# A change to a kernel

A Trainium2 kernel in Tile. Each change is traced through the code before it is run; then its result is given, and at the end why.

## The inputs

From the reference program:

~~~python
D_MODEL = 1024
BATCH = 1
SEQ = 512
DEPTH = 2
HEAD_DIM = 64
SB_HEADS = 4
MLA_HEADS = 4
RWKV_HEADS = 8
SB_WIDTH = SB_HEADS * HEAD_DIM
MLA_WIDTH = MLA_HEADS * HEAD_DIM
RWKV_WIDTH = RWKV_HEADS * HEAD_DIM
MIX_WIDTH = SB_WIDTH + MLA_WIDTH + RWKV_WIDTH
MLA_Q_LORA = 192
MLA_KV_LORA = 128
MLA_NOPE_DIM = 64
MLA_ROPE_DIM = 32
MLA_V_DIM = HEAD_DIM
ROPE_THETA = 10000.0
RWKV_DECAY_LORA = 64
RWKV_AAA_LORA = 64
RWKV_GATE_LORA = 128
RWKV_GN_EPS = 64e-5
SB_COLS = 3 * SB_WIDTH
MLA_COLS = MLA_Q_LORA + MLA_KV_LORA + MLA_ROPE_DIM
RWKV_COLS = 3 * RWKV_WIDTH + RWKV_DECAY_LORA + RWKV_AAA_LORA + RWKV_GATE_LORA
IN_COLS = SB_COLS + MLA_COLS + RWKV_COLS
D_FF = 2816
CONV_WIDTH = 3
Q_BLOCK = 128
LN_EPS = 1e-5
RMS_EPS = 1e-6
DEEPNORM_ALPHA = (2 * DEPTH) ** 0.25
DEEPNORM_BETA = (8 * DEPTH) ** -0.25
N_MIXERS = 2
N_LAYERS_A = (DEPTH + N_MIXERS - 1) // N_MIXERS
N_LAYERS_B = DEPTH // N_MIXERS
LRU_WIDTH = D_MODEL
LRU_HEADS = 4
CONV_WIDTH_2 = 4
LRU_C = 8.0
def setup_inputs(seed=0):
    out = dict(first_inputs(seed))
    for name, value in second_inputs(seed + 1).items():
        if name != "x":
            out[name + "_2"] = value
    return out
def setup_inputs(seed=0):
    import zlib
    import numpy as np
    out = dict(_drawn_inputs(seed))
    spreads = {}
    factors = {'mla_q_norm': 8.0,
     'mla_kv_norm': 8.0,
     'rwkv_w2': 8.0,
     'rwkv_a0': 7.211,
     'rwkv_k_k': 5.611,
     'rwkv_k_a': 4.78,
     'rwkv_gn_g': 8.0,
     'rwkv_gn_b': 8.0,
     'ffn_conv_b': 8.0,
     'norm_mix_g_2': 3.414,
     'lru_b_y_2': 8.0,
     'lru_b_in_2': 5.911,
     'lru_conv_b_2': 5.516,
     'lru_b_a_2': 8.0,
     'lru_b_x_2': 8.0,
     'lru_b_out_2': 22.199,
     'norm_ffn_g_2': 3.641,
     'pool_scale_2': 4.137}
    for name, (base, spread) in spreads.items():
        noise = np.random.default_rng([zlib.crc32(name.encode()), seed]).standard_normal(out[name].shape)
        drawn = base * np.exp(spread * noise) if base else spread * noise
        out[name] = __import__('jax').numpy.asarray(drawn.astype(out[name].dtype))
    for name, factor in factors.items():
        out[name] = (out[name] * factor).astype(out[name].dtype)
    return out
~~~

## The kernel

This version passes the check below. Parts that the changes do not touch are left out, as marked.

~~~python
import math
from contextlib import ExitStack
import numpy as np
import concourse.bass as bass
import concourse.tile as tile
from concourse import mybir
F32 = mybir.dt.float32
F32R = mybir.dt.float32r
AF = mybir.ActivationFunctionType
ALU = mybir.AluOpType
AX = mybir.AxisListType
P = 128
S = 512
D = 1024
NK = D // P
DFF = 2816
NF1 = DFF // P
DFF2 = 4096
NF2 = DFF2 // P
# ... lines 20 to 26 stand in the diff
    if _PCOLS:
        return _PCOLS
    at = 0
    def add(name, n):
        nonlocal at
        _PCOLS[name] = (at, n)
        at += n
    for l in range(DEPTH):
        for n, c in (("mu", 14), ("w0", 4), ("a0", 4), ("kk", 4), ("ka", 4), ("rk", 4), ("gng", 4), ("gnb", 4),
# ... lines 36 to 43 left out
    _PCOLS["_total"] = (at, 0)
    return _PCOLS
def _blk(w):
    k, m = w.shape
    return np.ascontiguousarray(w.reshape(k // P, P, m // P, P).transpose(2, 1, 0, 3))
def _cols(v):
    return np.asarray(v).reshape(-1, P).T
def host_layout(i):
# ... lines 52 to 54 left out
    o["xT"] = np.ascontiguousarray(i["x"][0].T.reshape(NK, P, S))
# ... lines 56 to 61 left out
    wins, winv, smalls = [], [], []
    for l in range(DEPTH):
        mu = i["rwkv_mu"][l]
        r_, k_, v_, lo_, gd_ = mu[:512], mu[512:1024], mu[1024:1536], mu[1536:1664], mu[1664:1792]
        put(f"mu{l}", np.concatenate([_cols(lo_), _cols(gd_), _cols(r_), _cols(k_), _cols(v_)], 1))
        for n, s in (("w0", "rwkv_w0"), ("a0", "rwkv_a0"), ("kk", "rwkv_k_k"), ("ka", "rwkv_k_a"),
# ... lines 68 to 70 left out
        put(f"rk{l}", _cols(i["rwkv_r_k"][l].reshape(-1)))
        put(f"cw{l}", np.concatenate([_cols(i["ffn_conv_w"][l][t]) for t in range(3)], 1))
# ... lines 73 to 77 left out
        put(f"nfg{l}", _cols(i["norm_ffn_g_2"][l]))
        w = i["w_in"][l]
        sb, mla, rw = w[:, :768], w[:, 768:1120], w[:, 1120:]
        kr = mla[:, 320:352]
        krs = np.concatenate([kr[:, 16:], kr[:, :16]], 1)
        cols = [rw[:, 1536:1664], rw[:, 1664:1792]]
# ... lines 84 to 94 stand in the diff
        ukv = i["mla_w_ukv"][l].reshape(128, 4, 128)
        uq2 = np.zeros((P, 512), f)
        uq2[:64] = uq[128:]
        smalls.append(np.concatenate([
            np.concatenate([i["rwkv_w2"][l], i["rwkv_a2"][l]], 0), i["rwkv_g2"][l], uq[:128], uq2,
            ukv[:, :, :64].reshape(128, 256), ukv[:, :, 64:].reshape(128, 256)], 1))
    o["w_in"] = np.stack(wins)
    o["w_inv"] = np.stack(winv)
# ... lines 103 to 105 left out
    for l in range(DEPTH):
        b = _blk(i["ffn_w_up"][l])
        up.append(np.stack([b[:NF1], b[NF1:]], 1))
# ... lines 109 to 114 left out
    def bd(w):
        return w.reshape(4, 2, P, 256).transpose(0, 2, 1, 3)
    o["l_wax"] = np.ascontiguousarray(np.stack([bd(i["lru_w_a_2"][0]), bd(i["lru_w_x_2"][0])], 2))
    o["p_w"] = np.ascontiguousarray(bd(i["pool_w_2"][0]).reshape(2, 2, P, 2, 256).transpose(0, 2, 1, 3, 4))
# ... lines 119 to 122 left out
    put("cw2", np.concatenate([_cols(i["lru_conv_w_2"][0][t]) for t in range(4)], 1))
    put("cb2", _cols(i["lru_conv_b_2"][0]))
    put("ba", _cols(i["lru_b_a_2"][0].reshape(-1)))
    put("bx", _cols(i["lru_b_x_2"][0].reshape(-1)))
# ... lines 127 to 135 left out
    strict = (s64[:, None] < t64[None]).astype(f)
    incl = (s64[:, None] <= t64[None]).astype(f)
    ident = np.eye(P, dtype=f)
    i2 = (s64[:, None] == t64[None]).astype(f)
    kq = (p[:, None] < p[None]).astype(f)
    sel = np.zeros((P, 2), f)
    sel[:64, 0] = 1
    sel[64:, 1] = 1
    bd64 = sel @ sel.T
    selk = np.zeros((P, P), f)
    for r in range(32):
# ... lines 147 to 155 stand in the diff
    for n, a in parts:
        _CON[n] = (at, a.shape[1])
        at += a.shape[1]
    o["con"] = np.concatenate([a for _, a in parts], 1).astype(f)
    inv = 1.0 / (10000.0 ** (np.arange(0, 32, 2, dtype=f) / 32))
    ang = np.arange(S, dtype=f)[None] * inv.astype(f)[:, None]
    rope = np.zeros((P, S), f)
# ... lines 163 to 166 left out
    rst = np.ones((P, S), f)
    rst[:, ::64] = 0
    cnt = np.arange(1, S + 1, dtype=f)
    rc = [np.broadcast_to((1.0 / np.minimum(cnt, f(w))).astype(f), (P, S)) for w in (2, 4, 8, 16)]
    o["con2"] = np.concatenate([rope, rst] + rc, 1).astype(f)
    return o
_CON = {}
_NAMES = ["xT", "prm", "con", "con2", "w_in", "w_inv", "small", "w_o", "w_up", "w_dn", "w_mod", "l_wy",
          "l_win", "l_wout", "l_wax", "p_w", "f_w1", "f_w2"]
class K:
    def __init__(self, ctx, tc, a, out, dbg=None):
        self.tc, self.nc, self.a, self.out, self.dbg = tc, tc.nc, a, out, dbg or {}
        ep = ctx.enter_context
        self.cp = ep(tc.tile_pool(name="cp", bufs=1))
        self.xp = ep(tc.tile_pool(name="xp", bufs=1))
        self.wp = ep(tc.tile_pool(name="wp", bufs=1))
        self.dp = ep(tc.tile_pool(name="dp", bufs=1, space=bass.MemoryType.DRAM))
        self.n = 0
    def nm(self, s):
        self.n += 1
        return f"{s}_{self.n}"
    def slot(self, name="t", shape=(P, S), dt=F32, tag=None, bufs=None):
        pool, dtag, dbufs = self.phase
        if tag == "xh":
            pool, bufs = self.xp, 16
        elif tag is None:
            tag, bufs = dtag, dbufs
        else:
            bufs = bufs or self.tags[tag]
        return pool.tile(list(shape), dt, tag=tag, name=self.nm(name), bufs=bufs)
    def slotr(self, name="r", tag=None):
        return self.slot(name, dt=F32R, tag=tag)
    def ps(self, name="ps", shape=(P, S), tag="ps"):
        bufs = self.pst[tag]
        return self.psp.tile(list(shape), F32, tag=tag, name=self.nm(name), bufs=bufs)
    def tiny(self, w, name="ty"):
        return self.cp.tile([P, w], F32, tag=f"ty{w}", name=self.nm(name), bufs=12)
# ... lines 204 to 214 left out
    def wload(self, src, kk, cols):
        nc = self.nc
        raw = self.wp.tile([P, kk, cols], F32, tag="raw", name=self.nm("raw"), bufs=3)
        nc.sync.dma_start(raw, src)
        hi = self.wp.tile([P, kk, cols], F32R, tag="whi", name=self.nm("whi"), bufs=2)
        lo = self.wp.tile([P, kk, cols], F32R, tag="wlo", name=self.nm("wlo"), bufs=2)
        nc.scalar.activation(hi, raw, AF.Copy)
        nc.vector.tensor_tensor(lo, raw, hi.bitcast(F32), op=ALU.subtract)
        return hi, lo
    def mm3(self, out, w, k, x, start, stop, cols=slice(0, P)):
        hi, lo = w
        xh, xl = x
        nc = self.nc
        nc.tensor.matmul(out, hi[:, k, cols], xh, start=start, stop=False)
        nc.tensor.matmul(out, hi[:, k, cols], xl, start=False, stop=False)
        nc.tensor.matmul(out, lo[:, k, cols], xh, start=False, stop=stop)
    def split(self, t, tag=None):
        nc = self.nc
        hi, lo = self.slotr("xh", tag), self.slotr("xl", tag)
        nc.scalar.activation(hi, t, AF.Copy)
        nc.vector.tensor_tensor(lo, t, hi.bitcast(F32), op=ALU.subtract)
        return hi, lo
    def gemm(self, src, xs):
        ps = self.ps("g")
        nk = len(xs)
        for k0 in range(0, nk, 8):
            kn = min(8, nk - k0)
            w = self.wload(src[:, k0:k0 + kn], kn, P)
# ... lines 243 to 251 left out
    def con(self, name):
        a, n = _CON[name]
        return self.con_t[:, a:a + n]
    def setup(self):
        nc, cp, a = self.nc, self.cp, self.a
        self.prm_t = cp.tile([P, _pcols()["_total"][0]], F32, name="prm_t")
        nc.scalar.dma_start(self.prm_t, a["prm"])
        self.con_t = cp.tile([P, a["con"].shape[1]], F32, name="con_t")
        nc.scalar.dma_start(self.con_t, a["con"])
        self.ident = self.con("ident")
        def mkr(nm_, src):
# ... lines 263 to 272 stand in the diff
        self.omu = cp.tile([P, 28], F32, name="omu")
        self.kap = cp.tile([P, 8], F32, name="kap")
        for l in range(DEPTH):
            nc.vector.tensor_scalar(self.omu[:, 14 * l:14 * l + 14], self.prms(f"mu{l}"), -1.0, 1.0,
                                    op0=ALU.mult, op1=ALU.add)
            nc.vector.tensor_scalar(self.kap[:, 4 * l:4 * l + 4], self.prms(f"ka{l}"), -1.0, 1.0,
                                    op0=ALU.mult, op1=ALU.add)
        self.rope = cp.tile([P, S], F32, name="rope")
        nc.scalar.dma_start(self.rope, a["con2"][:, 0:S])
        self.rst = cp.tile([P, S], F32, name="rst")
        nc.scalar.dma_start(self.rst, a["con2"][:, S:2 * S])
        self.xhl = []
        for k in range(NK):
            t = self.slot("x")
            nc.scalar.dma_start(t, a["xT"][k])
            self.xhl.append(self.split(t, "xh"))
        self.xd = a["xT"]
    def stats_begin(self):
        self.s1 = self.s2 = None
    def stats_add(self, y, mean=True):
        nc = self.nc
        sq = self.slot("sq")
        nc.scalar.activation(sq, y, AF.Square)
        if self.s2 is None:
            self.s1, self.s2 = y, sq
        else:
            n2 = self.slot("s2")
            nc.vector.tensor_tensor(n2, self.s2, sq, op=ALU.add)
# ... lines 301 to 305 left out
    def rows(self, stat, n, tag="ps"):
        ps = self.ps("row", tag=tag)
        for b in range(4):
            self.nc.tensor.matmul(ps[:, b * P:(b + 1) * P], stat[:, b:b + 1].to_broadcast([P, P]), self.ident,
                                  start=True, stop=True)
        return ps
    def stats_end(self, width, eps, mean=True):
        nc = self.nc
        ps = self.ps("st")
        for b in range(4):
            bs = slice(b * P, (b + 1) * P)
# ... lines 317 to 334 left out
        nm = self.tiny(4)
# ... lines 336 to 341 left out
    def layer_norm(self, ys, g, b, keep=False):
        nc = self.nc
        ra, rb = self.stats_end(float(D), 1e-5)
        x, hl = [], []
        xd = self.dp.tile([NK, P, S], F32, tag="xd", name=self.nm("xd"), bufs=2)
        for k in range(NK):
# ... lines 348 to 350 left out
            nc.vector.tensor_tensor(t2, t, rb, op=ALU.add)
            xk = self.slot("x")
            nc.scalar.activation(xk, t2, AF.Identity, scale=self.prm(g, k), bias=self.prm(b, k))
            if keep:
                x.append(xk)
            else:
                nc.scalar.dma_start(xd[k], xk)
                hl.append(self.split(xk, "xh"))
        self.x, self.xhl, self.xd = x, hl, xd
    def rms_mod(self, gcol, scol):
        nc = self.nc
        ra, _ = self.stats_end(float(D), 1e-6, mean=False)
        hl, hs = [], []
        for k in range(NK):
# ... lines 365 to 367 left out
            nc.scalar.activation(h, t, AF.Identity, scale=gcol(k), bias=scol(k))
            hs.append(h)
        return hs
    def modulation(self, i):
        nc = self.nc
        if i == 0:
            cs = self.cp.tile([P, 8], F32, name="cond_s")
            nc.scalar.activation(cs, self.prms("c"), AF.Sigmoid)
            self.cond = self.cp.tile([P, 8], F32, name="cond")
            nc.vector.tensor_tensor(self.cond, cs, self.prms("c"), op=ALU.mult)
        ps = self.ps("mod")
# ... lines 379 to 385 stand in the diff
                    nc.vector.tensor_scalar(n, raw, self.cond[:, k:k + 1], None, op0=ALU.mult)
                else:
                    nc.vector.scalar_tensor_tensor(n, raw, self.cond[:, k:k + 1], acc, op0=ALU.mult, op1=ALU.add)
                acc = n
# ... lines 390 to 402 stand in the diff
        nc.scalar.activation(t, ps, AF.Identity, scale=self.omu[:, 14 * l + j:14 * l + j + 1])
        nc.vector.scalar_tensor_tensor(t[:, 1:], ps[:, 0:S - 1], self.prm(f"mu{l}", j), t[:, 1:],
                                       op0=ALU.mult, op1=ALU.add)
        return t
    def pre_tile(self, n, shape=(P, S), bufs=1):
        return self.slot(n, shape, tag="p_" + n, bufs=bufs)
    def rwkv_pre(self, l, hp, r, k, v, st):
        nc = self.nc
        V, A, G, T = nc.vector, nc.scalar, nc.gpsimd, nc.tensor
        pt_ = self.pre_tile
        wt = self.slot("wt", (P, 2, P), tag="wt", bufs=2)
        nc.sync.dma_start(wt[:, 0], self.a["small"][l, :, hp * P:(hp + 1) * P])
        nc.sync.dma_start(wt[:, 1], self.a["small"][l, :, S + hp * P:S + (hp + 1) * P])
        pw = self.ps("pw", tag="rw")
        T.matmul(pw, wt[0:64, 0], st["wd"][0:64, :], start=True, stop=True)
        cs = pt_("cs")
        A.activation(cs, pw, AF.Sigmoid, bias=self.prm(f"w0{l}", hp))
        pa = self.ps("pa", tag="rw")
        T.matmul(pa, wt[64:128, 0], st["wd"][64:128, :], start=True, stop=True)
        a = pt_("a")
        A.activation(a, pa, AF.Sigmoid, bias=self.prm(f"a0{l}", hp))
        V.tensor_tensor_scan(cs, self.rst, cs, 0.0, op0=ALU.mult, op1=ALU.add)
        pt = pt_("P")
        A.activation(pt, cs, AF.Exp, scale=-CDEC)
        pi = pt_("Pi")
        A.activation(pi, cs, AF.Exp, scale=CDEC)
        km = pt_("km")
        V.tensor_scalar(km, a, self.prm(f"ka{l}", hp), self.kap[:, 4 * l + hp:4 * l + hp + 1], op0=ALU.mult,
                        op1=ALU.add)
        V.tensor_tensor(km, km, k, op=ALU.mult)
        kraw = k
        V.tensor_scalar(kraw, k, self.prm(f"kk{l}", hp), None, op0=ALU.mult)
        sq = pt_("sq")
        A.activation(sq, kraw, AF.Square)
        pss = self.ps("pss", tag="rw")
        for b in range(4):
            T.matmul(pss[:, 2 * b:2 * b + 2], sq[:, b * P:(b + 1) * P], self.con("sel"), start=True, stop=True)
# ... lines 440 to 457 left out
        be = a
        V.tensor_tensor(be, a, kraw, op=ALU.mult)
        V.tensor_tensor(be, be, pi, op=ALU.mult)
        beh = pt_("beh")
        V.tensor_tensor(c3(beh), c3(be), pc, op=ALU.mult)
        ka = pi
        V.tensor_tensor(ka, km, pi, op=ALU.mult)
        kah = km
        V.tensor_tensor(c3(kah), c3(ka), pc, op=ALU.mult)
        R = [self.slot("R", (P, 4, 2, 64), tag="grp") for _ in range(2)]
        al = pt_("al")
        for h in range(2):
            A.activation(c3(al)[:, h:8:2], ar[h][:, :, 0, :], AF.Copy)
        def tr(src):
            ps = self.ps("tr", (P, 4, 2, 64), tag="rw")
            for b in range(4):
                T.transpose(ps[:, b].rearrange("p j t -> p (j t)"), src[:, b * P:(b + 1) * P], self.ident)
            return ps
        pal = tr(al)
        for j in range(2):
            A.activation(R[j][:, :, 0, :], pal[:, :, j, :], AF.Copy)
        pbe = tr(beh)
        nb = self.slot("nb", (P, 4, 2, 64), tag="grp")
        V.tensor_tensor(nb, pbe, nq.unsqueeze(3).to_broadcast([P, 4, 2, 64]), op=ALU.mult)
        pka = tr(kah)
        kt = pt_("kt", (P, 4, 2, 64))
        A.activation(kt, pka, AF.Copy)
        pv = tr(v)
        vt = pt_("vt", (P, 4, 2, 64))
        A.activation(vt, pv, AF.Copy)
        bv = self.slot("bv", tag="grp")
        V.tensor_tensor(bv, v, pb, op=ALU.mult)
        AD = [self.slot("AD", (P, 2, 4, 64), tag="grp") for _ in range(2)]
        Bm, Em = pt_("B", (P, 2, 4, 64)), pt_("E", (P, 2, 4, 64))
        for j in range(2):
            rows = slice(64 * j, 64 * j + 64)
            pad = self.ps("pad", (P, 4, 2, 64), tag="rw")
            pbe2 = self.ps("pbe2", (P, 4, 2, 64), tag="rw")
            for c in range(8):
                o = slice(64 * (c % 2), 64 * (c % 2) + 64)
                rhs = ar[c % 2][rows, c // 2].rearrange("p q t -> p (q t)")
                T.matmul(pad[o, c // 2].rearrange("p q t -> p (q t)"), be[rows, c * 64:c * 64 + 64], rhs,
# ... lines 500 to 510 stand in the diff
        pvv = [self.ps("pvv", (P, 4, 2, 64), tag="rw") for _ in range(2)]
        for j in range(2):
            q = slice(64 * j, 64 * j + 64)
            for c in range(8):
                o = slice(64 * (c % 2), 64 * (c % 2) + 64)
                T.matmul(pbv[o, j, c // 2], Bm[o, j, c // 2], vt[o, c // 2, j, :], start=True, stop=True)
                T.matmul(pvv[c % 2][q, c // 2, 0], vt[o, c // 2, j, :], Em[o, j, c // 2], start=True, stop=True)
                T.matmul(pvv[c % 2][q, c // 2, 1], kt[o, c // 2, j, :], vt[o, c // 2, j, :], start=True, stop=True)
        for j in range(2):
            A.activation(R[j][:, :, 1, :], pbv[:, j], AF.Copy)
        EV, N0 = self.slot("EV", (P, 8, 64), tag="grp"), self.slot("N0", (P, 8, 64), tag="grp")
        for h in range(2):
            A.activation(EV[:, h:8:2], pvv[h][:, :, 0], AF.Copy)
            A.activation(N0[:, h:8:2], pvv[h][:, :, 1], AF.Copy)
        return dict(ar=ar, nb=nb, AD=AD, R=R, bv=bv, pc=pcs, EV=EV, N0=N0, wt=wt)
    def rwkv_inverse(self, sts):
        nc = self.nc
        V = nc.vector
        nu = 8 * len(sts)
        np_ = 4 * nu
        d1 = self.dp.tile([nu, 4, 32, 32], F32, tag="d1", name=self.nm("d1"), bufs=2)
        d2 = self.dp.tile([nu, 4, 32, 32], F32, tag="d2", name=self.nm("d2"), bufs=2)
# ... lines 533 to 539 left out
        x = self.slot("xinv", (P, 1024), tag="big", bufs=2)
        nc.sync.dma_start(x[0:np_], d1.rearrange("u i s t -> (u i) (s t)"))
        tmp = self.slot("tinv", (P, 1024), tag="big", bufs=2)
# ... lines 543 to 545 left out
        for j in range(1, 31):
            n = 31 - j
            sh = [np_, j, n]
# ... lines 549 to 553 left out
    def rwkv_join(self, s, d2, n):
        nc = self.nc
        V, A, T = nc.vector, nc.scalar, nc.tensor
# ... lines 557 to 589 left out
    def rwkv_post(self, l, hp, s, tts, st):
        nc = self.nc
        V, A, T, G = nc.vector, nc.scalar, nc.tensor, nc.gpsimd
        X = s["R"]
# ... lines 594 to 598 left out
        qt = lambda n: self.slot(n, (P, 8, 64), tag="q_" + n, bufs=1)
# ... lines 600 to 602 left out
        for h in range(2):
            o = slice(64 * h, 64 * h + 64)
            c = slice(h, 8, 2)
            pr = self.ps("pr", (P, 4, 2, 64), tag="rw")
# ... lines 607 to 619 left out
        for c in range(1, 7):
            pz = self.ps("pz", (P, 64), tag="rw")
# ... lines 622 to 625 left out
            V.tensor_tensor(Z[:, c], pz, N[:, c], op=ALU.add)
        py = self.ps("py", (P, 8, 64), tag="rw")
        for c in range(1, 8):
            for j in range(2):
                q = slice(64 * j, 64 * j + 64)
# ... lines 631 to 634 left out
        y2 = self.slot("y2", tag="q_y2", bufs=1)
        A.activation(y2, y, AF.Square)
        pst = self.ps("pst", (P, 2, 4, 2), tag="rw")
        for b in range(4):
            T.matmul(pst[:, 0, b], y[:, b * P:(b + 1) * P], self.con("sel"), start=True, stop=True)
            T.matmul(pst[:, 1, b], y2[:, b * P:(b + 1) * P], self.con("sel"), start=True, stop=True)
        pstf = pst.rearrange("p a b j -> p (a b j)")
        m, mm, v, rs, nm = (self.tiny(8) for _ in range(5))
        V.tensor_scalar(m, pstf[:, 0:8], 1.0 / 64, None, op0=ALU.mult)
        V.tensor_scalar(v, pstf[:, 8:16], 1.0 / 64, 64e-5, op0=ALU.mult, op1=ALU.add)
        V.tensor_tensor(mm, m, m, op=ALU.mult)
        V.tensor_tensor(v, v, mm, op=ALU.subtract)
        G.tensor_tensor(rs, v, self.mhalf, op=ALU.pow)
        V.scalar_tensor_tensor(nm, m, -1.0, rs, op0=ALU.mult, op1=ALU.mult)
        pra, prb = self.ps("pra", tag="rw"), self.ps("prb", tag="rw")
        for b in range(4):
            for j in range(2):
                q = slice(64 * j, 64 * j + 64)
                T.matmul(pra[q, b * P:(b + 1) * P], rs[:, 2 * b + j:2 * b + j + 1].to_broadcast([P, 64]), self.ident,
                         start=True, stop=True)
                T.matmul(prb[q, b * P:(b + 1) * P], nm[:, 2 * b + j:2 * b + j + 1].to_broadcast([P, 64]), self.ident,
                         start=True, stop=True)
        V.tensor_tensor(y, y, pra, op=ALU.mult)
        V.tensor_tensor(y, y, prb, op=ALU.add)
        A.activation(y2, y, AF.Identity, scale=self.prm(f"gng{l}", hp), bias=self.prm(f"gnb{l}", hp))
        V.tensor_tensor(y2, y2, s["bv"], op=ALU.add)
        pg = self.ps("pgate", tag="rw")
# ... lines 662 to 741 stand in the diff
        self.tags = dict(grp=20, rk=6)
        win = lambda j: self.gemm(a["w_in"][l, j], self.xhl)
        one = lambda n: self.slot(n, tag="i_" + n, bufs=1)
        st = {}
        lora = self.shift_mix(win(0), l, 0, "i_wd", 1)
        A.activation(lora[0:64], lora[0:64], AF.Tanh)
        st["wd"] = lora
        gd = self.shift_mix(win(1), l, 1, "i_gd", 1)
        A.activation(gd, gd, AF.Sigmoid)
        st["gd"] = gd
        def pre(hp):
            r = self.shift_mix(win(2 + 3 * hp), l, 2 + hp, "rk")
            k = self.shift_mix(win(3 + 3 * hp), l, 6 + hp, "rk")
            v = self.shift_mix(win(4 + 3 * hp), l, 10 + hp, "rk")
# ... lines 756 to 789 stand in the diff
            sqs = []
            for z, (t, n) in enumerate(tiles):
                s_ = self.slot("msq", tag="xh")
                A.activation(s_[0:n], t[0:n], AF.Square)
                sqs.append(s_)
            for b in range(4):
# ... lines 796 to 798 left out
            v = self.tiny(4)
            V.tensor_scalar(v, ps[:, 0:4], 1.0 / width, 1e-6, op0=ALU.mult, op1=ALU.add)
            r = self.tiny(4)
            nc.gpsimd.tensor_tensor(r, v, self.mhalf[:, 0:4], op=ALU.pow)
            return self.rows(r, 4, "at")
        def mla_proj():
            rq = sumrow([(cqa, 128), (cqb, 64)], 192.0)
            V.scalar_tensor_tensor(cqa, cqa, self.prm(f"qn{l}", 0), rq, op0=ALU.mult, op1=ALU.mult)
            V.scalar_tensor_tensor(cqb[0:64], cqb[0:64], self.prm(f"qn{l}", 1)[0:64], rq[0:64], op0=ALU.mult,
                                   op1=ALU.mult)
            rk = sumrow([(ckv, 128)], 128.0)
            V.scalar_tensor_tensor(ckv, ckv, self.prm(f"kvn{l}", 0), rk, op0=ALU.mult, op1=ALU.mult)
            V.tensor_tensor(cqb[64:128], cqb[64:128], self.rope[64:128], op=ALU.mult)
            pk = self.ps("pkr", tag="at")
            T.matmul(pk[64:128], self.con("selk")[64:128, 64:128], cqb[64:128], start=True, stop=True)
            A.activation(cqb[64:128], pk[64:128], AF.Copy)
            wv = self.slot("wv", (P, 256), tag="wv", bufs=1)
            nc.sync.dma_start(wv, a["small"][l, :, 2304:2560])
            vm = []
            for bp in range(2):
                pv = self.ps("mv", tag="at")
                for b in range(2):
                    T.matmul(pv[:, b * 256:(b + 1) * 256], ckv[:, (2 * bp + b) * P:(2 * bp + b + 1) * P], wv,
                             start=True, stop=True)
                t = one(f"vm{bp}")
                A.activation(t, pv, AF.Copy)
                vm.append(t)
# ... lines 826 to 838 stand in the diff
                nc.sync.dma_start(wh[0:64, 128:256], a["small"][l, 0:64, 1536 + h * P:1536 + (h + 1) * P])
                nc.sync.dma_start(wh[:, 256:320], a["small"][l, :, 2048 + h * 64:2048 + (h + 1) * 64])
                pq = self.ps("pq", tag="at")
                T.matmul(pq, wh[:, 0:128], cqa, start=True, stop=False)
                T.matmul(pq, wh[0:64, 128:256], cqb[0:64], start=False, stop=True)
                qt = self.slot("qt", tag="xh")
                A.activation(qt[0:64], pq[0:64], AF.Copy)
                V.tensor_tensor(qt[64:128], pq[64:128], self.rope[64:128], op=ALU.mult)
                pk = self.ps("pk", tag="at")
                T.matmul(pk[0:64], wh[:, 256:320], ckv, start=True, stop=True)
# ... lines 849 to 855 stand in the diff
        def post(hp, sts, d2):
            tts = self.rwkv_join(sts[hp % 2], d2, hp % 2)
            mix[4 + hp] = self.rwkv_post(l, hp, sts[hp % 2], tts, st)
        post(0, sts, d2)
        post(1, sts, d2)
        sts2 = [pre(2), pre(3)]
# ... lines 862 to 864 left out
        vm = mla_proj()
        mla_pair(0, vm)
        mla_pair(1, vm)
        post(2, sts2, d3)
        post(3, sts2, d3)
        self.stats_begin()
        ys = []
        for m in range(NK):
            ps = self.gemm(a["w_o"][l, m], mix)
            y = self.slot("y")
            V.scalar_tensor_tensor(y, self.xin(m), ALPHA, ps, op0=ALU.mult, op1=ALU.add)
            self.stats_add(y)
            ys.append(y)
        self.layer_norm(ys, f"ln1g{l}", f"ln1b{l}")
    def ffn1(self, l):
# ... lines 880 to 886 stand in the diff
            t = self.slot("cv")
            A.activation(t, pa, AF.Identity, scale=self.prm(f"cw{l}", 2 * NF1 + f), bias=self.prm(f"cb{l}", f))
            V.scalar_tensor_tensor(t[:, 1:], pa[:, 0:S - 1], self.prm(f"cw{l}", NF1 + f), t[:, 1:], op0=ALU.mult,
                                   op1=ALU.add)
            V.scalar_tensor_tensor(t[:, 2:], pa[:, 0:S - 2], self.prm(f"cw{l}", f), t[:, 2:], op0=ALU.mult,
                                   op1=ALU.add)
            A.activation(t, t, AF.Gelu)
# ... lines 894 to 899 stand in the diff
            ps = self.gemm(a["w_dn"][l, m], hid)
            y = self.slot("y")
            V.scalar_tensor_tensor(y, self.xin(m), ALPHA, ps, op0=ALU.mult, op1=ALU.add)
            self.stats_add(y)
            ys.append(y)
        self.layer_norm(ys, f"ln2g{l}", f"ln2b{l}", keep=l == DEPTH - 1)
    def lru(self, hs, mod):
        nc, a = self.nc, self.a
        V, A, T = nc.vector, nc.scalar, nc.tensor
        hl = [self.split(h, "xh") for h in hs]
        gate = []
        for m in range(NK):
            ps = self.gemm(a["l_wy"][m], hl)
            u = self.slot("gy")
            A.activation(u, ps, AF.Identity, bias=self.prm("by", m))
            q = self.slot("gq")
            A.activation(q, u, AF.Square)
            V.tensor_scalar(q, q, 2 * 0.044715 * math.sqrt(2 / math.pi), 2 * math.sqrt(2 / math.pi), op0=ALU.mult,
                            op1=ALU.add)
            V.tensor_tensor(q, q, u, op=ALU.mult)
            A.activation(q, q, AF.Sigmoid)
            V.tensor_tensor(u, u, q, op=ALU.mult)
            gate.append(u)
        e = self.cp.tile([P, 8], F32, name="lam_e")
        A.activation(e, self.prms("lam"), AF.Abs)
        A.activation(e, e, AF.Exp, scale=-1.0)
        A.activation(e, e, AF.Ln, bias=1.0)
        n = self.cp.tile([P, 8], F32, name="lam_n")
        V.tensor_scalar(n, self.prms("lam"), -1.0, 0.0, op0=ALU.mult, op1=ALU.max)
        V.tensor_tensor(n, n, e, op=ALU.add)
        pl8 = self.cp.tile([P, 8], F32, name="pl8")
        V.tensor_scalar(pl8, n, 8.0, None, op0=ALU.mult)
        nl8 = self.cp.tile([P, 8], F32, name="nl8")
        V.tensor_scalar(nl8, n, -8.0, None, op0=ALU.mult)
        xr = []
        for m in range(NK):
# ... lines 936 to 945 left out
        for hd in range(4):
            xh = [self.split(xr[2 * hd + k]) for k in range(2)]
            wts = [self.wload(a["l_wax"][hd, :, z], 2, 256) for z in range(2)]
            for m in range(2):
# ... lines 950 to 958 left out
                av = self.slot("av")
# ... lines 960 to 984 left out
    def pool_mix(self, hs, mod):
        nc, a = self.nc, self.a
        V, A = nc.vector, nc.scalar
        ps2 = self.cp.tile([P, 8], F32, name="ps2")
        V.tensor_tensor(ps2, mod[:, 16:24], self.prms("psc"), op=ALU.mult)
        for g in range(4):
# ... lines 991 to 995 left out
            for k in range(2):
                cur = hs[2 * g + k]
                for s in range(g + 1):
                    sh = 1 << s
# ... lines 1000 to 1007 left out
            for m in range(2):
                c = 2 * g + m
                ps = self.ps("pool")
                for k in range(2):
                    self.mm3(ps, w, 2 * (g % 2) + k, pl[k], k == 0, k == 1, cols=slice(m * P, m * P + P))
# ... lines 1013 to 1015 left out
        self.stats_begin()
        for c in range(NK):
            self.stats_add(self.x[c], mean=False)
    def ffn2(self, i, hs, mod):
        nc, a = self.nc, self.a
        V, A = nc.vector, nc.scalar
        hl = [self.split(h, "xh") for h in hs]
        acc = [None] * NK
        self.stats_begin()
        for g in range(2):
            hid = []
            for f in range(16 * g, 16 * g + 16):
# ... lines 1028 to 1032 left out
                hid.append(self.split(h))
            for m in range(NK):
                ps = self.gemm(a["f_w2"][i, m, :, 16 * g:16 * g + 16], hid)
                x = self.slot("x")
                V.scalar_tensor_tensor(x, ps, mod[:, 40 + m:41 + m], self.x[m], op0=ALU.mult, op1=ALU.add)
                self.x[m] = x
                if g == 1:
                    self.stats_add(x, mean=False)
    def pool(self, ctx, name, n, tag="s", pst=None):
        self.pst = pst or dict(ps=8)
        self.psp = ctx.enter_context(self.tc.tile_pool(name=name + "p", bufs=1, space=bass.MemoryType.PSUM))
        self.tags = {}
        self.phase = (ctx.enter_context(self.tc.tile_pool(name=name, bufs=1)), tag, n)
# ... lines 1046 to 1052 stand in the diff
                if l == 0:
                    self.setup()
                self.mixer(l)
                self.tapx(f"ln1_{l}")
            with ExitStack() as c:
# ... lines 1058 to 1071 stand in the diff
        self.stats_begin()
        for k in range(NK):
            self.stats_add(self.x[k], mean=False)
        for i in range(DEPTH):
            mod, gm = mods[i]
            hs = self.rms_mod(lambda k: gm[:, k:k + 1], lambda k: mod[:, k:k + 1])
            self.stats_begin()
            if i == 0:
                self.lru(hs, mod)
            else:
                self.pool_mix(hs, mod)
            self.tap(f"mx_{i}", self.x)
            hs = self.rms_mod(lambda k: gm[:, 8 + k:9 + k], lambda k: mod[:, 24 + k:25 + k])
            self.ffn2(i, hs, mod)
            self.tap(f"ff_{i}", self.x)
        ra, _ = self.stats_end(float(D), 1e-6, mean=False)
        for k in range(NK):
            t = self.slot("fin")
            V.scalar_tensor_tensor(t, self.x[k], self.prm("fng", k), ra, op0=ALU.mult, op1=ALU.mult)
            nc.sync.dma_start(self.out[k], t)
# ... lines 1092 to 1094 left out
def kernel(**inputs):
# ... lines 1096 to 1100 left out
    for n in _NAMES:
        arr = np.ascontiguousarray(host[n])
        arrays["in_" + n] = arr
        a[n] = nc.dram_tensor("in_" + n, arr.shape, mybir.dt.from_np(arr.dtype), kind="ExternalInput").ap()
    out = nc.dram_tensor("out_y", (NK, P, S), F32, kind="ExternalOutput").ap()
# ... lines 1106 to 1110 left out
~~~

## The check

Each version is built for the chip and then run in the instruction-level simulator with its race detector on. The run must end, and the outputs must be finite and agree with the reference within bounds. A version can fail by a data race, a semaphore race, a deadlock, NaN or inf, wrong values, a read of memory that it has not written, or a refusal by the build. The simulator fills memory that was never written with NaN and refuses most reads of bytes that still belong to an earlier tile. Tile gives a tile its slot at its first write; tiles of one tag take their slots in the order in which the code first writes them, while other ready work may be reordered; a deadlock over slots is found when the kernel is built.

## Change 1, to the kernel above

~~~diff
--- before.py
+++ after.py
@@ -20,7 +20,7 @@
 DEPTH = 2
 ALPHA = (2 * DEPTH) ** 0.25
 CDEC = math.exp(-0.5)
-NSLOT = 60
+NSLOT = 56
 BIG = 1e30
 _PCOLS = {}
 def _pcols():
@@ -84,11 +84,10 @@
         for hp in range(4):
             for q in range(3):
                 cols.append(rw[:, q * 512 + hp * P:q * 512 + (hp + 1) * P])
-        cols += [sb[:, :512]]
+        cols += [sb[:, :256]]
         cols += [mla[:, :128], mla[:, 128:192], kr, krs, mla[:, 192:320]]
         wins.append(_blk(np.concatenate(cols, 1)))
-        v = sb[:, 512:768].reshape(2, 4, P, 256).transpose(0, 2, 1, 3)
-        winv.append(np.ascontiguousarray(v))
+        winv.append(np.ascontiguousarray(sb[:, 256:768].reshape(4, 2, P, 512).transpose(0, 2, 1, 3)))
         uq = i["mla_w_uq"][l].reshape(192, 4, 96)
         rp = uq[:, :, 64:]
         uq = np.concatenate([uq, rp[:, :, 16:], rp[:, :, :16]], 2).reshape(192, 512)
@@ -147,9 +146,9 @@
         for a in (64, 96):
             for b in (64, 96):
                 selk[a + r, b + r] = 1
-    parts = [("ident", ident), ("mad", np.concatenate([strict, incl], 1)), ("mbe", np.concatenate([strict, incl], 1)),
-             ("i2", i2), ("kq", kq), ("big", BIG * (1 - kq)), ("neg", -BIG * kq),
-             ("tri", (p[:, None] >= p[None]).astype(f)), ("ones", np.ones((P, P), f)), ("sel", sel), ("bd", bd64),
+    parts = [("ident", ident), ("msk", np.concatenate([strict, incl], 1)),
+             ("i2", i2), ("rev", ident[::-1]), ("neg", -BIG * kq),
+             ("nrev", -BIG * (p[:, None] + p[None] <= P - 1).astype(f)), ("ones", np.ones((P, 1), f)), ("sel", sel), ("bd", bd64),
              ("selk", selk)]
     _CON.clear()
     at = 0
@@ -263,10 +262,11 @@
             t = cp.tile([P, P], F32R, name=nm_)
             nc.scalar.activation(t, src, AF.Copy)
             return t
-        self.tri_r = mkr("tri_r", self.con("tri"))
-        self.ones_r = mkr("ones_r", self.con("ones"))
         self.ident_r = mkr("ident_r", self.ident)
-        self.big_r = mkr("big_r", self.con("big"))
+        self.neg_r = mkr("neg_r", self.con("neg"))
+        self.nrev_r = mkr("nrev_r", self.con("nrev"))
+        self.zero1 = cp.tile([P, 1], F32, name="zero1")
+        nc.vector.memset(self.zero1, 0.0)
         self.one1 = self.con("ones")[:, 0:1]
         self.mhalf = cp.tile([P, 8], F32, name="mhalf")
         nc.vector.memset(self.mhalf, -0.5)
@@ -379,7 +379,7 @@
         for j in range(6):
             acc = None
             for k in range(NK):
-                raw = self.wp.tile([P, 1024], F32, tag="raw", name=self.nm("rawm"), bufs=3)
+                raw = self.slot("rawm", (P, 1024), tag="rawm", bufs=2)
                 nc.sync.dma_start(raw, self.a["w_mod"][i, k * P:(k + 1) * P, j * 1024:(j + 1) * 1024])
                 n = self.slot("acc", (P, 1024), tag="acc", bufs=2)
                 if acc is None:
@@ -390,13 +390,14 @@
             for m in range(8):
                 nc.tensor.matmul(ps[:, j * 8 + m:j * 8 + m + 1], acc[:, m * P:(m + 1) * P], self.one1,
                                  start=True, stop=True)
+            yield
         mod = self.cp.tile([P, 48], F32, name=f"mod{i}")
         nc.vector.tensor_tensor(mod, ps[:, 0:48], self.prms(f"bmod{i}"), op=ALU.add)
         gm = self.cp.tile([P, 16], F32, name=f"gmod{i}")
         for h, (s, g) in enumerate(((1, "nmg"), (4, "nfg"))):
             nc.vector.scalar_tensor_tensor(gm[:, 8 * h:8 * h + 8], mod[:, 8 * s:8 * s + 8], 1.0,
                                            self.prms(f"{g}{i}"), op0=ALU.add, op1=ALU.mult)
-        return mod, gm
+        self.mods.append((mod, gm))
     def shift_mix(self, ps, l, j, tag, bufs=None):
         nc = self.nc
         t = self.slot("mix", tag=tag, bufs=bufs)
@@ -500,11 +501,11 @@
                          start=True, stop=True)
                 T.matmul(pbe2[o, c // 2].rearrange("p q t -> p (q t)"), ka[rows, c * 64:c * 64 + 64], rhs,
                          start=True, stop=True)
-            mad = self.con("mad").rearrange("p (q t) -> p q t", t=64)
+            mad = self.con("msk").rearrange("p (q t) -> p q t", t=64)
             for b in range(4):
                 V.scalar_tensor_tensor(AD[j][:, :, b, :], pad[:, b], nq[:, b, j:j + 1], mad, op0=ALU.mult,
                                        op1=ALU.mult)
-            mbe = self.con("mbe").rearrange("p (q t) -> p q t", t=64)
+            mbe = self.con("msk").rearrange("p (q t) -> p q t", t=64)
             for q, dst in ((0, Bm), (1, Em)):
                 V.tensor_tensor(dst[:, j], pbe2[:, :, q, :], mbe[:, q:q + 1].to_broadcast([P, 4, 64]), op=ALU.mult)
         pbv = self.ps("pbv", (P, 2, 4, 64), tag="rw")
@@ -662,80 +663,71 @@
         T.matmul(pg, s["wt"][:, 1], st["gd"], start=True, stop=True)
         V.tensor_tensor(y2, y2, pg, op=ALU.mult)
         return self.split(y2, "xh")
-    def sb_head(self, h, qc, kc, vt, pav):
+    def sb_pair_(self, hp, qc, kr, vr, pav):
         nc = self.nc
         V, A, T = nc.vector, nc.scalar, nc.tensor
-        j = h % 2
-        r = slice(64 * j, 64 * j + 64)
         X = lambda n: self.slot(n, tag="xh")
-        run = None
-        ws = [None] * 4
-        for kb in range(3, -1, -1):
-            n = S - P * kb
-            pz = self.ps("pz", tag="at")
-            T.matmul(pz[:, 0:n], kc[r, kb * P:kb * P + P], qc[r, kb * P:], start=True, stop=True)
-            w = X("w")
-            A.activation(w[:, 0:n], pz[:, 0:n], AF.Copy)
-            e = X("e")
-            A.activation(e[:, 0:n], w[:, 0:n], AF.Abs)
-            A.activation(e[:, 0:n], e[:, 0:n], AF.Exp, scale=-1.0)
-            A.activation(e[:, 0:n], e[:, 0:n], AF.Ln, bias=1.0)
-            V.scalar_tensor_tensor(e[:, 0:n], w[:, 0:n], 0.0, e[:, 0:n], op0=ALU.max, op1=ALU.add)
-            V.tensor_tensor(e[:, 0:P], e[:, 0:P], self.con("kq"), op=ALU.mult)
-            sh, sl = self.slotr("sh", "xh"), self.slotr("sl", "xh")
-            A.activation(sh[:, 0:n], e[:, 0:n], AF.Copy)
-            V.tensor_tensor(sl[:, 0:n], e[:, 0:n], sh[:, 0:n].bitcast(F32), op=ALU.subtract)
-            pi = self.ps("pi", tag="at")
-            T.matmul(pi[:, 0:n], self.tri_r, sh[:, 0:n], start=True, stop=False)
-            T.matmul(pi[:, 0:n], self.tri_r, sl[:, 0:n], start=False, stop=False)
-            if run is not None:
-                T.matmul(pi[:, P:n], self.ones_r, rh[:, 0:n - P], start=False, stop=False)
-                T.matmul(pi[:, P:n], self.ones_r, rl[:, 0:n - P], start=False, stop=False)
-            T.matmul(pi[:, 0:P], self.ident_r, self.big_r, start=False, stop=True)
-            V.tensor_tensor(w[:, 0:n], w[:, 0:n], pi[:, 0:n], op=ALU.subtract)
-            A.activation(w[:, 0:n], w[:, 0:n], AF.Exp)
-            if kb > 0:
-                if run is not None:
-                    V.tensor_tensor(e[:, P:n], e[:, P:n], run[:, 0:n - P], op=ALU.add)
-                    rh, rl = self.slotr("rh", "xh"), self.slotr("rl", "xh")
-                    A.activation(rh[:, 0:n], e[:, 0:n], AF.Copy)
-                    V.tensor_tensor(rl[:, 0:n], e[:, 0:n], rh[:, 0:n].bitcast(F32), op=ALU.subtract)
-                else:
-                    rh, rl = sh, sl
-                run = e
-            ws[kb] = w
-        for kb in range(4):
-            T.matmul(pav[r, kb * P:], vt[kb // 2][:, (kb % 2) * 256 + h * 64:(kb % 2) * 256 + h * 64 + 64],
-                     ws[kb][:, 0:S - P * kb], start=kb == 0, stop=kb == 3)
-    def mla_head(self, h, qt, kt, vt, pav):
+        for qb in range(4):
+            n = P * (qb + 1)
+            ws = []
+            for j in range(2):
+                r = slice(64 * j, 64 * j + 64)
+                ps = self.ps("ss", tag="at")
+                T.matmul(ps[:, 0:n], qc[r, qb * P:n], kr[r, S - n:S], start=True, stop=False)
+                T.matmul(ps[:, 0:P], self.ident_r, self.nrev_r, start=False, stop=True)
+                w, kp = X("w"), X("kp")
+                A.activation(kp[:, 0:n], ps[:, 0:n], AF.Sigmoid, scale=-1.0)
+                A.activation(w[:, 0:n], ps[:, 0:n], AF.Sigmoid)
+                V.tensor_tensor_scan(kp[:, 0:n], kp[:, 0:n], self.zero1.to_broadcast([P, n]), 1.0, op0=ALU.mult,
+                                     op1=ALU.add)
+                V.tensor_tensor(w[:, 1:n], w[:, 1:n], kp[:, 0:n - 1], op=ALU.mult)
+                ws.append(w)
+            self.av(hp, qb, ws, vr, pav, lambda m: 3 - qb + m)
+    def av(self, hp, qb, ws, vt, pav, blk):
+        nc = self.nc
+        A, T, V = nc.scalar, nc.tensor, nc.vector
+        n = P * (qb + 1)
+        wt = []
+        for j in range(2):
+            pt = self.ps("pt", tag="at")
+            for m in range(qb + 1):
+                T.transpose(pt[:, m * P:m * P + P], ws[j][:, m * P:m * P + P], self.ident)
+            w = self.slot("pT", tag="xh")
+            if j == 0:
+                A.activation(w[:, 0:n], pt[:, 0:n], AF.Copy)
+            else:
+                V.tensor_copy(w[:, 0:n], pt[:, 0:n])
+            wt.append(w)
+        for m in range(qb + 1):
+            kb = blk(m)
+            for j in range(2):
+                h = 2 * hp + j
+                T.matmul(pav[64 * j:64 * j + 64, qb * P:n],
+                         vt[kb // 2][:, (kb % 2) * 256 + h * 64:(kb % 2) * 256 + h * 64 + 64],
+                         wt[j][:, m * P:m * P + P], start=m == 0, stop=m == qb)
+    def mla_pair_(self, hp, qts, kts, vt, pav):
         nc = self.nc
         V, A, T = nc.vector, nc.scalar, nc.tensor
-        r = slice(64 * (h % 2), 64 * (h % 2) + 64)
         sc = 96.0 ** -0.5
         for qb in range(4):
             n = P * (qb + 1)
-            ps = self.ps("ms", tag="at")
-            T.matmul(ps[:, 0:n], qt[:, qb * P:n], kt[:, 0:n], start=True, stop=False)
-            T.matmul(ps[:, qb * P:n], self.ident, self.con("neg"), start=False, stop=True)
-            mx = self.tiny(1)
-            V.tensor_reduce(mx, ps[:, 0:n], axis=AX.X, op=ALU.max)
-            nb = self.tiny(1)
-            V.tensor_scalar(nb, mx, -sc, None, op0=ALU.mult)
-            p = self.slot("p", tag="xh")
-            rs = self.tiny(1)
-            A.activation(p[:, 0:n], ps[:, 0:n], AF.Exp, bias=nb, scale=sc, accum_out=rs)
-            ri = self.tiny(1)
-            V.reciprocal(ri, rs)
-            dg = self.cp.tile([P, P], F32, tag="dg", name=self.nm("dg"), bufs=2)
-            V.tensor_scalar(dg, self.ident, ri, None, op0=ALU.mult)
-            pt = self.ps("pt", tag="at")
-            for kb in range(qb + 1):
-                T.matmul(pt[:, kb * P:kb * P + P], p[:, kb * P:kb * P + P], dg, start=True, stop=True)
-            w = self.slot("pT", tag="xh")
-            A.activation(w[:, 0:n], pt[:, 0:n], AF.Copy)
-            for kb in range(qb + 1):
-                T.matmul(pav[r, qb * P:n], vt[kb // 2][:, (kb % 2) * 256 + h * 64:(kb % 2) * 256 + h * 64 + 64],
-                         w[:, kb * P:kb * P + P], start=kb == 0, stop=kb == qb)
+            ws = []
+            for j in range(2):
+                ps = self.ps("ms", tag="at")
+                T.matmul(ps[:, 0:n], qts[j][:, qb * P:n], kts[j][:, 0:n], start=True, stop=False)
+                T.matmul(ps[:, qb * P:n], self.ident_r, self.neg_r, start=False, stop=True)
+                mx = self.tiny(1)
+                V.tensor_reduce(mx, ps[:, 0:n], axis=AX.X, op=ALU.max)
+                nb = self.tiny(1)
+                V.tensor_scalar(nb, mx, -sc, None, op0=ALU.mult)
+                p = self.slot("p", tag="xh")
+                rs = self.tiny(1)
+                A.activation(p[:, 0:n], ps[:, 0:n], AF.Exp, bias=nb, scale=sc, accum_out=rs)
+                ri = self.tiny(1)
+                V.reciprocal(ri, rs)
+                V.tensor_scalar(p[:, 0:n], p[:, 0:n], ri, None, op0=ALU.mult)
+                ws.append(p)
+            self.av(hp, qb, ws, vt, pav, lambda m: m)
     def mixer(self, l):
         nc, a = self.nc, self.a
         V, A, T = nc.vector, nc.scalar, nc.tensor
@@ -756,34 +748,38 @@
             return self.rwkv_pre(l, hp, r, k, v, st)
         sts = [pre(0), pre(1)]
         d2 = self.rwkv_inverse(sts)
-        sq, sk = [], []
-        for q in range(4):
+        sq = []
+        for q in range(2):
             ps = win(14 + q)
             t = one(f"sq{q}")
-            A.activation(t, ps, AF.Copy, scale=0.125 if q < 2 else 1.0)
-            (sq if q < 2 else sk).append(t)
-        w0 = self.wload(a["w_inv"][l, 0], 4, 256)
-        w1 = self.wload(a["w_inv"][l, 1], 4, 256)
-        sv = []
-        for bp in range(2):
-            pv = self.ps("sbv")
-            for b in range(2):
-                bs = slice((2 * bp + b) * P, (2 * bp + b + 1) * P)
-                o = pv[:, b * 256:(b + 1) * 256]
-                for k in range(NK):
-                    wh, wl = w0 if k < 4 else w1
-                    xh, xl = self.xhl[k]
-                    T.matmul(o, xh[:, bs], wh[:, k % 4], start=k == 0, stop=False)
-                    T.matmul(o, xl[:, bs], wh[:, k % 4], start=False, stop=False)
-                    T.matmul(o, xh[:, bs], wl[:, k % 4], start=False, stop=k == 7)
-            t = one(f"sv{bp}")
-            A.activation(t, pv, AF.Copy)
-            sv.append(t)
+            A.activation(t, ps, AF.Copy, scale=0.125)
+            sq.append(t)
+        wkv = [self.wload(a["w_inv"][l, q], 2, S) for q in range(4)]
+        kr, vr = [one(f"kr{q}") for q in range(2)], [one(f"vr{q}") for q in range(2)]
+        for b in range(4):
+            bs = slice(b * P, b * P + P)
+            ps = self.ps("kv")
+            for k in range(NK):
+                wh, wl = wkv[k // 2]
+                xh, xl = self.xhl[k]
+                T.matmul(ps, xh[:, bs], wh[:, k % 2], start=k == 0, stop=False)
+                T.matmul(ps, xl[:, bs], wh[:, k % 2], start=False, stop=False)
+                T.matmul(ps, xh[:, bs], wl[:, k % 2], start=False, stop=k == 7)
+            kv = self.slot("kv", tag="kv", bufs=1)
+            A.activation(kv, ps, AF.Copy)
+            rb = 3 - b
+            pr = self.ps("krv", tag="at")
+            for hp in range(2):
+                T.transpose(pr[:, hp * P:hp * P + P], kv[:, hp * P:hp * P + P], self.con("rev"))
+            T.matmul(pr[:, 256:512], self.con("rev"), kv[:, 256:512], start=True, stop=True)
+            for hp in range(2):
+                A.activation(kr[hp][:, rb * P:rb * P + P], pr[:, hp * P:hp * P + P], AF.Copy)
+            V.tensor_copy(vr[rb // 2][:, (rb % 2) * 256:(rb % 2) * 256 + 256], pr[:, 256:512])
         def evac(ps, n):
             t = one(n)
             A.activation(t, ps, AF.Copy)
             return t
-        cqa, cqb, ckv = evac(win(18), "cqa"), evac(win(19), "cqb"), evac(win(20), "ckv")
+        cqa, cqb, ckv = evac(win(16), "cqa"), evac(win(17), "cqb"), evac(win(18), "ckv")
         mix = [None] * 8
         def sumrow(tiles, width):
             ps = self.ps("mst", tag="at")
@@ -826,13 +822,13 @@
             return vm
         def sb_pair(hp):
             pav = self.ps("sbo", tag="av")
-            for j in range(2):
-                self.sb_head(2 * hp + j, sq[hp], sk[hp], sv, pav)
+            self.sb_pair_(hp, sq[hp], kr[hp], vr, pav)
             o = self.slot("sbo", tag="xh")
             A.activation(o, pav, AF.Copy)
             mix[hp] = self.split(o, "xh")
         def mla_pair(hp, vm):
             pav = self.ps("mo", tag="av")
+            qts, kts = [], []
             for h in (2 * hp, 2 * hp + 1):
                 wh = self.slot("wh", (P, 320), tag="wh", bufs=1)
                 nc.sync.dma_start(wh[:, 0:128], a["small"][l, :, 1024 + h * P:1024 + (h + 1) * P])
@@ -849,7 +845,9 @@
                 kt = self.slot("kt", tag="xh")
                 A.activation(kt[0:64], pk[0:64], AF.Copy)
                 V.tensor_copy(kt[64:128], cqb[64:128])
-                self.mla_head(h, qt, kt, vm, pav)
+                qts.append(qt)
+                kts.append(kt)
+            self.mla_pair_(hp, qts, kts, vm, pav)
             o = self.slot("mo", tag="xh")
             A.activation(o, pav, AF.Copy)
             mix[2 + hp] = self.split(o, "xh")
@@ -880,7 +878,7 @@
         nc, a = self.nc, self.a
         V, A = nc.vector, nc.scalar
         hid = []
-        self.stats_begin()
+        gen = self.modulation(l)
         for f in range(NF1):
             pa = self.gemm(a["w_up"][l, f, 0], self.xhl)
             pg = self.gemm(a["w_up"][l, f, 1], self.xhl)
@@ -894,6 +892,10 @@
             h = self.slot("hd")
             V.tensor_tensor(h, t, pg, op=ALU.mult)
             hid.append(self.split(h))
+            if f % 3 == 2:
+                next(gen, None)
+        for _ in gen:
+            pass
         self.stats_begin()
         ys = []
         for m in range(NK):
@@ -1046,7 +1048,7 @@
     def build(self):
         nc, a = self.nc, self.a
         V, A = nc.vector, nc.scalar
-        mods = []
+        self.mods = []
         for l in range(DEPTH):
             with ExitStack() as c:
                 self.pool(c, f"mx{l}", 20, "grp", dict(ps=2, rw=3, at=2, av=1))
@@ -1058,14 +1060,13 @@
                 self.pool(c, f"ff{l}", NSLOT)
                 self.ffn1(l)
                 self.tapx(f"ln2_{l}")
-                mods.append(self.modulation(l))
                 if l == DEPTH - 1:
                     for k in range(NK):
                         nc.scalar.dma_start(self.xd[k], self.x[k])
         with ExitStack() as c:
             self.pool(c, "blk2", NSLOT)
             self.x = [self.xin(k) for k in range(NK)]
-            self.second(mods)
+            self.second(self.mods)
     def second(self, mods):
         nc, a = self.nc, self.a
         V, A = nc.vector, nc.scalar
~~~

### Trace

1. Hunks in order.
- `NSLOT` 60 to 56: default tag of pools `ff{l}` and `blk2`.
- `w_in` keeps only `sb[:, :256]`; `w_inv` becomes [4, P, 2, 512] per layer.
- Constants: `msk`, `rev`, `nrev` are new, `ones` is one column, and `kq`, `big`, `tri` are gone.
- `setup`: `neg_r`, `nrev_r`, `zero1`.
- `modulation`: `raw` moves to tag `rawm` (bufs 2). It becomes a generator that holds PSUM tile `mod` across `yield`.
- `rwkv_pre` reads `msk`.
- `sb_pair_`, `av`, `mla_pair_`: PSUM tags `at`, `av`; SBUF tags `xh`, `ty1`.
- `mixer`: `sq` has two tiles; four `wload` calls (tags `raw`, `whi`, `wlo`); `kr`, `vr`, `kv`, `krv`; `win(16..18)`.
- `sb_pair` and `mla_pair` call the pair forms.
- `ffn1` drives the generator and loses one `stats_begin`.
- `build` uses `self.mods`.

2. Host indices. The `w_in` blocks are 2 + 12 = 14, then q at 14 and 15, then 128 + (64+32+32) + 128 columns at 16, 17, 18. This agrees with `win(16), win(17), win(18)`. `reshape(4, 2, P, 512).transpose(0, 2, 1, 3)` puts row (q·2+z)·128+p at [q, p, z], so chunk k is `wkv[k // 2]`, index `k % 2`, as the loop reads it. `wload(…, 2, S)` is 2·512·4 = 4096 bytes per partition, equal to the old 4·256·4, so the slot size is unchanged.

3. Slots of `whi` and `wlo`. In `wload`:
`hi = self.wp.tile([P, kk, cols], F32R, tag="whi", name=self.nm("whi"), bufs=2)`, and `lo` likewise with `bufs=2`.
The new line is `wkv = [self.wload(a["w_inv"][l, q], 2, S) for q in range(4)]`. It writes hi0, hi1, hi2, hi3 under one tag of two slots. Can all four be served?
- hi0 takes a slot once the `win(14)` weights are released, and hi1 once those of `win(15)` are.
- hi2 needs a release of hi0 or hi1. A tile is released after all its accessors.
- Readers of hi0: `T.matmul(ps, xh[:, bs], wh[:, k % 2], …)` for k = 0, 1 in every b = 0..3. Readers of hi1: k = 2, 3 in every b.
So hi2 is written only after the b = 3 matmuls at k ≤ 1 or k ≤ 3. The old code held exactly two such pairs, `w0` and `w1`, which fitted the two slots.

4. Can the b = 3 matmuls run before hi2 exists? They write `ps = self.ps("kv")`, default tag `ps`, and the mixer pool is built with `dict(ps=2, rw=3, at=2, av=1)`.
- b = 0: takes slot A at k = 0 and runs k = 0..3 on hi0 and hi1. It stops at k = 4, which reads `wkv[2]`.
- b = 1: takes slot B, even with reordering, runs k = 0..3 and stops at k = 4.
- b = 2: needs a third `ps` slot. A is freed only after `A.activation(kv, ps, AF.Copy)` of b = 0, which follows k = 7.
- b = 3: comes after b = 2 in the tag's write order.
The cycle is: hi2 waits for the release of hi0, that release waits for b = 2 and b = 3 at k = 0, those wait for a `ps` slot, the slot waits for b = 0 at k = 4..7, and that matmul waits for hi2. The same loop holds through `wlo`. With two slots each for `whi` and `wlo`, four PSUM slots would be needed to break it, and the tag has two. The cycle holds on every schedule, in layer 0, and is a deadlock over slots found at build.

5. Refusals that could come earlier: space. The `ff` pool loses 4 slots × 2 KiB = 8 KiB and gains `rawm` at 2 × 4 KiB = 8 KiB, a net of zero, with `acc` already there. In the mixer, `sq2`, `sq3`, `sv0`, `sv1` (8 KiB) give way to `kr0`, `kr1`, `vr0`, `vr1` and `kv` (10 KiB), 2 KiB more. Against that, `con` goes from 128+128+64+5·128 = 960 to 128+64+3·128+1 = 577 of the changed columns, 1532 bytes fewer, and `dg` (2 × 512 bytes) and one F32R constant (512 bytes) leave `cp`. The mixer total shrinks slightly. `kv` passes `bufs=1`, so `bufs or self.tags[tag]` never looks up the missing key; `rawm` passes 2.

6. Operand legality. `T.matmul(ps[:, 0:n], …, start=True, stop=False)` has n ≤ 512, one bank. The mask matmul has both operands F32R, each written by `mkr` in `setup`. `V.tensor_copy(w[:, 0:n], pt[:, 0:n])` has one PSUM input. The scan reads `kp` and `zero1` broadcast, both from partition 0; `zero1` is set by `nc.vector.memset(self.zero1, 0.0)`. `T.transpose(…, self.con("rev"))` uses a permutation in place of the identity. The Trainium skill, TensorE: Matmul & The Clock Gate, gives the transpose as `in.T @ identity`, which would reverse the token columns; on other permutations the Trainium skill does not say. That point stays open. Lines 204 to 214 and 1046 onward are partly left out, so other uses of `kq` are not visible.

7. PSUM `at` and `av`. `krv` takes two transposes and a matmul, all overwriting disjoint columns, and its readers follow all three, with Tile ordering the ScalarE and VectorE reads in the bank. In `sb_pair_`, `ss` for j = 0, 1 fill both `at` slots and are released after the two sigmoids, before `pt` needs them. In `av`, j = 0 writes partitions 0..63 and j = 1 writes 64..127, each with `start=m == 0`. The Trainium skill, PSUM — Partial Sum Buffer, states that groups in different quadrants of a bank are independent, so interleaving them is sound.

8. Stick-breaking values. `kr[r, S - n:S]` column c is token n−1−c. The query is qb·128+p, so the key is not earlier than the query when p + c ≤ 127, which is the `nrev` mask. Masked entries give `kp` = 1 and `w` = 0. `w[:, 1:n] *= kp[:, 0:n-1]` is the exclusive product, and column 0 is always masked. Block m of `w` is reversed block 3−qb+m: for qb = 0 it is 3, for qb = 3 it is 0..3, matching `vr[rb // 2]`.

9. Generator. The `next` calls fall at f = 2, 5, …, 20, seven in all: six yields, and the seventh appends to `self.mods`. `mod` holds one of 8 `ps` slots while the gemms rotate through the other seven. The second `stats_begin` stands before `stats_add`. At f = 21 the default tag holds 44 `hid` tiles plus `cv` and `hd`, and later 44 + 8 `y` + `sq` + two `s2` = 55 of 56, from the printed lines; lines 301 to 305 are left out.

10. Weighing. The slot cycle of steps 3 and 4 is certain and needs no unseen line. The reversed transpose is only a possible refusal, and the count in step 9 belongs to a later phase. The build is expected to report a deadlock at the third `wload` of `wkv` in layer 0's mixer.

Verdict before the run: it deadlocks (chance of passing: 2 in 100).

### Result

The version deadlocked.

~~~text
DeadlockException: Deadlock detected!
Tile wh_507_2750 (needed by I-2751, InstDMACopy from kernel.py::834) is waiting for a slot of tag 'wh' of pool 'mx0' (bufs=1); all of that tag's slots are held by wh_502_2735.
Tile whi_168_973 (needed by I-975, InstActivation from kernel.py::220) is waiting for a slot of tag 'whi' of pool 'wp' (bufs=2); all of that tag's slots are held by whi_162_961, whi_165_967.
Tile raw_195_1157 (needed by I-1158, InstDMACopy from kernel.py::217) is waiting for a slot of tag 'raw' of pool 'wp' (bufs=3); all of that tag's slots are held by raw_167_971, raw_170_977, raw_190_1124.
Tile kv_183_1055 (needed by I-1056, InstMatmult from kernel.py::765) is waiting for a slot of tag 'ps' of pool 'mx0p' (bufs=2); all of that tag's slots are held by kv_177_987, kv_180_1021.
Tile wt_351_2112 (needed by I-2113, InstDMACopy from kernel.py::415) is waiting for a slot of tag 'wt' of pool 'mx0' (bufs=2); all of that tag's slots are held by wt_106_614, wt_295_1814.
Tile xh_240_1463 (needed by I-1465, InstActivation from kernel.py::233) is waiting for a slot of tag 'xh' of pool 'xp' (bufs=16); all of that tag's slots are held by xh_11_116, xh_14_122, xh_17_128, xh_20_134, xh_23_140, xh_2_98, xh_5_104, xh_8_110, xl_12_117, xl_15_123, xl_18_129, xl_21_135, xl_24_141, xl_3_99, xl_6_105, xl_9_111.
Tile T_700_3420 (needed by I-3421, InstMemset from kernel.py::562) is waiting for a slot of tag 'q_T' of pool 'mx0' (bufs=3); all of that tag's slots are held by T_657_3144, T_662_3175, T_695_3389.
Tile y2_268_1661 (needed by I-1662, InstActivation from kernel.py::637) is waiting for a slot of tag 'q_y2' of pool 'mx0' (bufs=1); all of that tag's slots are held by y2_230_1416.
If the tiles on a line above must be live at the same time, raise bufs= for their tag or give some of them another tag.
  line 1107, in kernel: with tile.TileContext(nc) as tc:
~~~

## Trying a fix

Steps 3 and 4: `whi_168_973` is hi2, blocked by `whi_162_961` and `whi_165_967`; `kv_183_1055` is block b = 2, blocked by `kv_177_987` and `kv_180_1021`. The repair must finish each weight pair across all four blocks, with four accumulators and no extra bank.

~~~diff
--- before.py
+++ after.py
@@ -755,19 +755,20 @@
             A.activation(t, ps, AF.Copy, scale=0.125)
             sq.append(t)
-        wkv = [self.wload(a["w_inv"][l, q], 2, S) for q in range(4)]
         kr, vr = [one(f"kr{q}") for q in range(2)], [one(f"vr{q}") for q in range(2)]
+        pkv = [self.ps("kv", tag=t) for t in ("ps", "ps", "at", "at")]
+        for q in range(4):
+            wh, wl = self.wload(a["w_inv"][l, q], 2, S)
+            for b in range(4):
+                bs = slice(b * P, b * P + P)
+                for k in (2 * q, 2 * q + 1):
+                    xh, xl = self.xhl[k]
+                    T.matmul(pkv[b], xh[:, bs], wh[:, k % 2], start=k == 0, stop=False)
+                    T.matmul(pkv[b], xl[:, bs], wh[:, k % 2], start=False, stop=False)
+                    T.matmul(pkv[b], xh[:, bs], wl[:, k % 2], start=False, stop=k == 7)
         for b in range(4):
-            bs = slice(b * P, b * P + P)
-            ps = self.ps("kv")
-            for k in range(NK):
-                wh, wl = wkv[k // 2]
-                xh, xl = self.xhl[k]
-                T.matmul(ps, xh[:, bs], wh[:, k % 2], start=k == 0, stop=False)
-                T.matmul(ps, xl[:, bs], wh[:, k % 2], start=False, stop=False)
-                T.matmul(ps, xh[:, bs], wl[:, k % 2], start=False, stop=k == 7)
             kv = self.slot("kv", tag="kv", bufs=1)
-            A.activation(kv, ps, AF.Copy)
+            A.activation(kv, pkv[b], AF.Copy)
             rb = 3 - b
-            pr = self.ps("krv", tag="at")
+            pr = self.ps("krv", tag="rw")
             for hp in range(2):
                 T.transpose(pr[:, hp * P:hp * P + P], kv[:, hp * P:hp * P + P], self.con("rev"))
~~~

Each weight pair is now released after its 24 matmuls, with the accumulators in two `ps` and two `at` slots. `krv` moves to `rw`, because with `kv` at one buffer an `at` slot would close a new cycle. No byte or bank is added. Remaining risks are hidden ones: `rev` passed to `T.transpose`, the exactly full 16 `xh` slots in `mla_pair(1, vm)`, and the 56-slot phases. They keep the chance moderate. Chance of passing: 66 in 100.

The patched version passed the check.

The run confirms that the deadlock is gone; the patched version was not run on a chip. The patch cures the fault and keeps what the change set out to do. "The repair must finish each weight pair" is too strong: four buffers each for `whi` and `wlo` would also break the cycle, if they fit. Block 0 now finishes only in the last weight pair's pass, so of the `kv` matmuls its evacuation can overlap only the 18 that follow for blocks 1 to 3. No run tested the `krv` hunk alone.

## Why change 1 failed

A slot is freed only after its tile's last reader, and `wload` gives `whi` and `wlo` two slots each, by `bufs=2`. A loop that reads every weight pair in every block can therefore get through only two pairs, unless all its blocks can be open at once. The kernel before the change was protected because `w0` and `w1` were its only pairs: both fitted, so each block could finish and free its PSUM slot.

On a chip. The build stops while the instructions are being ordered, so no program exists and nothing reaches a chip.

The trace in hindsight. Steps 3 and 4 decided it, and they hold. Step 9's sum, 44 + 8 + 1 + 2 = 55 of 56, adds up, but it covers only the printed lines of `stats_add` and leaves out any tile that `self.xin(m)` takes, whose body is not printed. It played no part in the failure. Step 6's open point on `T.transpose(…, self.con("rev"))` closes for the build and simulator, since the patched version keeps that operand; on a chip it was not run. Step 6's doubt about other uses of `kq` rested on left-out lines and closes the same way.

To carry over. When a change loads several weight tiles up front under one tag, count how many an accumulation group needs before it can finish and compare with that tag's `bufs`. If every output block reads all of them in one accumulation group that fills a PSUM slot, either all must fit at once, or every block needs its own PSUM slot, or the weights must be loaded again.
